# A change to a kernel

A Trainium2 kernel in raw Bass. Each change is traced through the code before it is run; then its result is given, and at the end why.

## The inputs

From the reference program:

~~~python
D_MODEL = 1024
BATCH = 1
SEQ = 256
DEPTH = 1
A_HEADS = 8
A_HEAD_DIM = 64
A_WIDTH = A_HEADS * A_HEAD_DIM
MOBA_BLOCK = 256
MOBA_TOPK = 3
MOBA_QCHUNK = 128
M_HEADS = 4
M_HEAD_DIM = 128
M_WIDTH = M_HEADS * M_HEAD_DIM
M_CONV = 4
M_CHUNK = 64
N_EXPERTS = 32
TOP_K = 4
D_FF = 1024
SWIGLU_LIMIT = 7.0
SWIGLU_ALPHA = 1.702
MOE_BLOCK = 256
ROPE_THETA = 10000.0
EPS = 1e-6
NEG = -1e30
IN_SIZES = (A_WIDTH, A_WIDTH, A_WIDTH, M_WIDTH, M_WIDTH, M_WIDTH, M_WIDTH, M_HEADS, M_HEADS, D_MODEL, D_MODEL)
IN_SPLITS = tuple(sum(IN_SIZES[:i + 1]) for i in range(len(IN_SIZES) - 1))
IN_COLS = sum(IN_SIZES)
kernel_name = 'hybrid_moba_mlstm_moe_block'
_drawn_inputs = setup_inputs
def setup_inputs(seed: int = 0) -> dict:
    key = jax.random.key(seed)
    ks = jax.random.split(key, 18)
    f32 = jnp.float32
    L = DEPTH
    def nrm(k, shape, scale):
        return jax.random.normal(k, shape, f32) * scale
    return {
        'x': nrm(ks[0], (BATCH, SEQ, D_MODEL), 1.0),
        'norm_mix_w': 1.0 + nrm(ks[1], (L, D_MODEL), 0.02),
        'w_in': nrm(ks[2], (L, D_MODEL, IN_COLS), D_MODEL ** -0.5),
        'm_conv_w': nrm(ks[3], (L, M_CONV, 2 * M_WIDTH), M_CONV ** -0.5),
        'm_conv_b': nrm(ks[4], (L, 2 * M_WIDTH), 0.01),
        'm_gate_bias': jnp.concatenate([nrm(ks[5], (L, M_HEADS), 0.1),
                                        3.0 + 3.0 * jax.random.uniform(ks[6], (L, M_HEADS), f32)], axis=-1),
        'm_head_norm_w': 1.0 + nrm(ks[7], (L, M_WIDTH), 0.02),
        'w_branch': nrm(ks[8], (L, A_WIDTH + M_WIDTH, D_MODEL), A_WIDTH ** -0.5),
        'w_out': nrm(ks[9], (L, D_MODEL, D_MODEL), D_MODEL ** -0.5),
        'norm_ffn_w': 1.0 + nrm(ks[10], (L, D_MODEL), 0.02),
        'w_router': nrm(ks[11], (L, D_MODEL, N_EXPERTS), D_MODEL ** -0.5),
        'b_router': nrm(ks[12], (L, N_EXPERTS), 0.01),
        'w_mlp1': nrm(ks[13], (L, N_EXPERTS, D_MODEL, 2 * D_FF), D_MODEL ** -0.5),
        'b_mlp1': nrm(ks[14], (L, N_EXPERTS, 2 * D_FF), 0.01),
        'w_mlp2': nrm(ks[15], (L, N_EXPERTS, D_FF, D_MODEL), D_FF ** -0.5),
        'b_mlp2': nrm(ks[16], (L, N_EXPERTS, D_MODEL), 0.01),
        'norm_final_w': 1.0 + nrm(ks[17], (D_MODEL,), 0.02),
    }
def setup_inputs(seed=0):
    import zlib
    import numpy as np
    out = dict(_drawn_inputs(seed))
    spreads = {}
    factors = {'m_conv_b': 3.531,
     'm_head_norm_w': 2.82,
     'b_mlp1': 8.0,
     'b_mlp2': 8.0,
     'norm_final_w': 2.869}
    for name, (base, spread) in spreads.items():
        noise = np.random.default_rng([zlib.crc32(name.encode()), seed]).standard_normal(out[name].shape)
        drawn = base * np.exp(spread * noise) if base else spread * noise
        out[name] = __import__('jax').numpy.asarray(drawn.astype(out[name].dtype))
    for name, factor in factors.items():
        out[name] = (out[name] * factor).astype(out[name].dtype)
    return out
~~~

## The kernel

This version passes the check below. Parts that the changes do not touch are left out, as marked.

~~~python
from contextlib import ExitStack
import numpy as np
import concourse.bass as bass
# ... lines 4 to 9 stand in the diff
AX = mybir.AxisListType.X
P = 128
S = 256
TT = S // P
D = 1024
KB = D // P
AH, ADH = 8, 64
MH, MDH = 4, 128
AW = AH * ADH
MW = MH * MDH
CONV = 4
E = 32
TOPK = 4
FF = 1024
C = 64
# ... lines 25 to 30 stand in the diff
O_MI = 3 * AW + 4 * MW
O_G = O_MI + 2 * MH
SLICES = ["mq", "mk", "mv", "aq", "ak", "av", "mo", "ga0", "ga1", "gm0", "gm1"]
# ... lines 34 to 39 left out
Q_OUT = Q_BRANCH + 4
Q_MOE = Q_OUT + 4
ITEMS = E + S * TOPK // C
PER_EXPERT = 12
# ... lines 44 to 46 left out
SLOTS = [(q + MIX_RING - 1) % MIX_RING for q in range(Q_MOE - 1)] + [MIX_RING]
SLOTS += list(range(MIX_RING + 1, RING)) + SLOTS[Q_BRANCH:Q_MOE]
assert sorted(SLOTS[Q_MOE:]) == list(range(RING))
# ... lines 50 to 58 stand in the diff
    c[:, K_ID:K_ID + P] = np.eye(P)
    inv = np.float32(10000.0) ** (-np.arange(0, ADH, 2, dtype=np.float32) / np.float32(ADH))
    for t in range(TT):
        ang = (p + P * t).astype(np.float32)[:, None] * inv[None, :].astype(np.float32)
        c[:, K_COS + ADH * t:K_COS + ADH * (t + 1)] = np.tile(np.cos(ang), 2)
        c[:, K_SIN + 32 * t:K_SIN + 32 * (t + 1)] = np.sin(ang)
    c[:, K_MASK:K_MASK + P] = np.where(p[None, :] <= p[:, None], 0.0, NEG)
    c[:, K_MASKT:K_MASKT + P] = np.where(p[:, None] <= p[None, :], 0.0, NEG)
    c[:, K_LOWER:K_LOWER + P] = p[:, None] < p[None, :]
    c[:, K_ONES:K_ONES + P] = 1.0
# ... lines 69 to 74 stand in the diff
def build(nc, x, norm_mix_w, w_in, m_conv_w, m_conv_b, m_gate_bias, m_head_norm_w, w_branch, w_out,
          norm_ffn_w, w_router, b_router, w_mlp1, b_mlp1, w_mlp2, b_mlp2, norm_final_w, table, out):
    with ExitStack() as ctx:
        def sb(name, shape, dt=F32):
            return ctx.enter_context(nc.sbuf_tensor(name, shape, dt))
        def sem(name):
            return ctx.enter_context(nc.semaphore(name))
        base = -(-nc.sbuf_base // 32) * 32
        ring = sb("ring", [P, RING, SLOT])
        cst = sb("cst", [P, K_END])
# ... lines 85 to 97 left out
        wr = sb("wr", [P, KB, E])
        brt = sb("brt", [P, E])
        st = sb("st", [P, 16])
        pre_at = -(-nc.sbuf_base // 32) * 32
        pre = sb("pre", [P, 2 * MH, S + 3])
# ... lines 103 to 115 left out
        sgm = sb("sgm", [P, TT, D])
        hm_at = -(-nc.sbuf_base // 32) * 32
# ... lines 118 to 131 left out
        wffn = smo[:, :, :].rearrange("p t n -> p (t n)")
        wfin = wm[:, :, :, :].rearrange("p h b s -> p (h b s)")[:, 0:D]
# ... lines 134 to 140 stand in the diff
        ylo = (yalo, ymlo)
        ohi = [nc.alloc_sbuf_tensor_at(f"out_hi{j}", [P, 2, D], F32R, offset=at)
               for j, at in enumerate((gr_at, qk_at, mqk_at, vaug_at))]
# ... lines 144 to 149 left out
        mx8 = sb("mx8", [P, TT, 16])
        pos = sb("pos", [P, TT, E + 1])
        gate = sb("gate", [P, TT, E + 1])
        cnt = sb("cnt", [1, 5, E])
# ... lines 154 to 169 stand in the diff
        B = [ctx.enter_context(nc.psum_tensor(f"bank{i}", [P, N], F32)) for i in range(8)]
        s_wffn = sem("norm_ffn_w_in")
        s_x, s_cst, s_rows = sem("x_in"), sem("constants_in"), sem("rows_in")
        s_small, s_small2, s_wr = sem("small_in"), sem("late_small_in"), sem("router_in")
        landed = [sem(f"slot{i}_landed") for i in range(RING)]
        slots_used = sem("slots_used")
        hi_ready, hi_used, lo_ready = sem("w_hi_ready"), sem("w_hi_used"), sem("w_lo_ready")
# ... lines 177 to 183 stand in the diff
        rows_turned, cols_ready = sem("rows_turned"), sem("cols_ready")
        xT_turned, xT_even, xT_odd = sem("xT_turned"), sem("xT_even"), sem("xT_odd")
# ... lines 186 to 199 left out
        branched, gated_br, merged = sem("branched"), sem("gated_branch"), sem("merged")
        mg_turned, mgT_ready, mixed, resid = sem("merged_turned"), sem("mergedT_ready"), sem("mixed"), sem("resid")
        logits_done, router = sem("logits_done"), sem("router")
        rexp = sem("router_exp")
        opened, gated_zero, yw_zero, b2_in, lgT_ready = (sem("opened"), sem("gated_zero"), sem("y_zero"), sem("b_mlp2_in"),
# ... lines 205 to 217 stand in the diff
        logit_sum = sem("logit_sum")
        zeros = sem("zeros")
        warmed, neg_top, chosen, gates_ready = sem("warmed"), sem("neg_top"), sem("chosen"), sem("gates_ready")
        out_sem = sem("out_stored")
        ident = cst[:, K_ID:K_ID + P]
        ones = cst[:, K_ONES:K_ONES + P]
        def wcol(i):
            return cols[:, i:i + 1]
        NORM_MIX, NORM_FFN, CONV_W, CONV_B, HEAD_W = 0, 8, 16, 48, 56
# ... lines 227 to 243 left out
        def _(sp):
            for t in range(TT):
                sp.dma_start(xs[:, t, :], x[0, t * P:(t + 1) * P, :]).then_inc(s_x, 16)
            sp.dma_start(cst[:, K_ID:K_ID + P], table[:, K_ID:K_ID + P]).then_inc(s_ident, 16)
# ... lines 248 to 253 stand in the diff
                src = w_in2[k0:k0 + HALF * P, c:c + N].rearrange("(k p) n -> p k n", p=P)
                sp.dma_start(raw(u), src).then_inc(landed[slot_of(u)], 16)
            for q0, w in ((Q_BRANCH, w_branch2), (Q_OUT, w_out2)):
                for j in range(4):
                    sp.wait_ge(slots_used, min(q0 + j - MIX_RING + 1, Q_BRANCH))
                    dst = ring[:, slot_of(q0 + j), :].rearrange("p (b n) -> p b n", b=2)
                    src = w[2 * P * j:2 * P * (j + 1), :].rearrange("(b p) n -> p b n", p=P)
                    sp.dma_start(dst, src).then_inc(landed[slot_of(q0 + j)], 16)
            def expert(e, freed):
                for i, at in enumerate(PAIRS):
                    sp.wait_ge(slots_used, freed(2 * i + 1))
# ... lines 265 to 272 left out
                    sp.dma_start(dst, src).then_inc(landed[at], 16)
            expert(0, lambda k: (Q_OUT, Q_OUT, Q_MOE)[k // 4])
            sp.wait_ge(tabled, 1)
            with sp.Fori(1, E) as e:
                before = sp.value_load(first_item[0:1, bass.ds(e, 1)], min_val=1, max_val=ITEMS - 1)
                expert(e, lambda k: before * PER_EXPERT + (Q_MOE - PER_EXPERT + k + 1))
            sp.wait_ge(out_sem, 16 * TT)
        @block.gpsimd
        def _(pool):
            pool.memset(warm[:, 1:2], 1.0).then_inc(pads, 1)
            pool.memset(pre[:, :, 0:3], 0.0).then_inc(pads, 1)
# ... lines 284 to 303 stand in the diff
            act.dma_start(rows[8:16, :], norm_ffn_w[0].rearrange("(a b) -> a b", b=P)).then_inc(s_rows, 16)
            act.dma_start(rows[16:48, :], m_conv_w[0].rearrange("j (a b) -> (j a) b", b=P)).then_inc(s_rows, 16)
# ... lines 306 to 309 left out
            for g in range(2):
                act.dma_start(gbias[:, g:g + 1], m_gate_bias[0, g * MH:(g + 1) * MH].rearrange("(h a) -> h a", a=1))\
# ... lines 312 to 319 stand in the diff
                          .then_inc(sumsq, 1)
                    act.wait_ge(meansq, TT * i + t + 1)
                    nc.scalar.activation(st[:, 4 + t:5 + t], st[:, 2 + t:3 + t], ACT.Sqrt).then_inc(root, 1)
            def take(name, outs, func=ACT.Copy):
                n = SLICES.index(name)
                act.wait_ge(slots_used, 2 * n + 2)
# ... lines 326 to 331 left out
            def split(*units):
                for u in units:
# ... lines 334 to 337 left out
                    nc.scalar.activation(hi_flat(u), ring[:, slot_of(u), :], ACT.Copy).then_inc(hi_ready, 1)
# ... lines 339 to 343 left out
            for k in (2, 3, 6, 7):
                act.wait_ge(xT_turned, k // 2 + 1)
                nc.scalar.activation(xhi[:, k, :], B[4 + k // 2][:, (k % 2) * S:(k % 2 + 1) * S], ACT.Copy,
                                     scale=wcol(NORM_MIX + k)).then_inc(xh_odd, 1)
# ... lines 348 to 350 left out
            nc.scalar.activation(wgh[:, :, 0:2 * 32].rearrange("p k (g m) -> p k g m", g=2)[:, :, :, 0:MH],
                                 wgate[:, :, :].rearrange("p k (g m) -> p k g m", g=2), ACT.Copy).then_inc(gate_hi, 1)
            split(2, 3)
            act.wait_ge(grow, 4)
            nc.scalar.activation(gr[:, 3, :], gr[:, 2, :], ACT.Exp, scale=-1.0).then_inc(gexp, 1)
# ... lines 356 to 358 left out
            def first_tap(g):
                act.wait_ge(taken["mk" if g else "mq"], 2)
                act.wait_ge(pads, 3)
                for b in range(MH * g, MH * (g + 1)):
                    nc.scalar.activation(mqk[:, b, :], pre[:, b, CONV - 1:CONV - 1 + S], ACT.Identity,
                                         scale=wcol(CONV_W + 2 * MH * (CONV - 1) + b), bias=wcol(CONV_B + b))\
# ... lines 365 to 407 left out
            def take_pT(h):
# ... lines 409 to 411 left out
                nc.scalar.activation(pt[:, h % 4, :], B[4 + h % 4][:, 0:3 * P], ACT.Copy).then_inc(pT_ready, 1)
# ... lines 413 to 436 left out
            act.dma_start(wffn, norm_ffn_w[0:1, :].broadcast_to([P, D])).then_inc(s_wffn, 16)
            act.wait_ge(apv, 4)
            act.dma_start(wfin, norm_final_w.rearrange("(a d) -> a d", a=1).broadcast_to([P, D]))\
               .then_inc(s_small2, 16)
            for t in range(TT):
                for b in range(2):
# ... lines 443 to 450 stand in the diff
                                     B[5 + 2 * t][:, :].rearrange("p (k s) -> p k s", k=4), ACT.Copy).then_inc(xT_odd, 1)
            preload(ACT.Exp)
# ... lines 453 to 455 left out
            def take_xg(ready):
                act.wait_ge(gath, ready)
                nc.scalar.activation(xg.rearrange("p (s q) -> p s q", s=ROWS),
                                     B[6][:, :].rearrange("p (q s) -> p s q", s=ROWS), ACT.Copy).then_inc(xg_out, 1)
# ... lines 460 to 473 stand in the diff
                act.wait_ge(normed, t + 1)
                act.dma_start(out[0, t * P:(t + 1) * P, :], xn[:, t, :]).then_inc(out_sem, 16)
# ... lines 476 to 481 stand in the diff
            def turn():
                pe.wait_ge(xn_ready, TT)
                for k in range(KB):
# ... lines 485 to 496 left out
            def project(n, between=None):
                if n >= 2:
                    pe.wait_ge(taken[SLICES[n - 2]], 2)
                for u in (2 * n, 2 * n + 1):
# ... lines 501 to 529 left out
                    last.then_inc(slots_used, 1)
# ... lines 531 to 536 left out
            nc.tensor.transpose(B[0][:, 0:60], rows[:, :], ident[0:60, 0:60]).then_inc(rows_turned, 1)
# ... lines 538 to 646 left out
            def turn_merged(t):
                for k in range(KB):
                    if k % 4 == 0:
                        pe.wait_ge(merged, 2 * t + k // 4 + 1)
# ... lines 651 to 654 left out
            for c in range(2 * TT):
# ... lines 656 to 680 left out
                else:
                    last.then_inc(slots_used, 4)
            for c in range(2 * TT):
# ... lines 684 to 688 left out
                for part in range(3):
# ... lines 690 to 693 left out
                    for k in range(KB):
# ... lines 695 to 702 left out
                        last = mm(B[(c + 2) % 4][:, :], y[:, k, :], w[:, k % 2, n * N:(n + 1) * N],
                                  start=(part == 0 and k == 0), stop=(part == 2 and k == KB - 1))
                if c < 2 * TT - 1:
                    last.then_inc(mixed, 1)
                else:
# ... lines 708 to 714 stand in the diff
            pe.wait_ge(xT_odd, 2)
            for a in range(2):
                for j in range(4):
                    last = mm(B[4][j * E:(j + 1) * E, 0:S], wr[:, 2 * j + a, :], xnT[:, 2 * j + a, :],
                              start=(a == 0), stop=(a == 1), skip_group_check=True)
            last.then_inc(logits_done, 1)
            pe.wait_ge(lgT_ready, 1)
# ... lines 722 to 728 stand in the diff
            mm(B[4][0:1, 0:E], ones[:, 0:1], sel[0], start=True, stop=False)
            mm(B[4][0:1, 0:E], ones[:, 0:1], sel[1], start=False, stop=True).then_inc(counted, 1)
            mm(B[6][:, 0:E], lower, sel[0], start=True, stop=True)
            mm(B[6][:, E:2 * E], lower, sel[1], start=True, stop=False)
            mm(B[6][:, E:2 * E], ones, sel[0], start=False, stop=True).then_inc(ranked, 1)
            def gather(ready):
                pe.wait_ge(onehot, ready)
                for t in range(TT):
                    for g in range(2):
# ... lines 738 to 787 stand in the diff
                        for g in range(2):
                            last = mm(B[4 + u][g * C:(g + 1) * C, :], xgT[:, k % 4, k // 4, :],
                                      ring[:, q, u * FF + g * N:u * FF + (g + 1) * N],
                                      start=False, stop=(k == KB - 1), skip_group_check=True)
                    if k % 2:
                        last.then_inc(slots_used, 2)
                scatter(scat)
                gather(2 * i + 4)
                pe.wait_ge(act_ready, i + 1)
                for j in range(4):
                    last = nc.tensor.transpose(B[7 if j < 2 else 4][:, (j % 2) * P:(j % 2 + 1) * P],
                                               actv[:, j * P:(j + 1) * P], ident)
                    if j == 1:
# ... lines 801 to 807 stand in the diff
                    q = PAIRS[4 + h]
                    pe.wait_ge(landed[q], e * 16 + 16 * (loads_before(Q_MOE + KB + 2 * h) + 1))
                    for j in range(4):
                        for g in range(2):
                            last = mm(B[7][g * C:(g + 1) * C, :], actT[:, j, h * C:(h + 1) * C],
                                      ring[:, q + j // 2, (j % 2) * D + g * N:(j % 2) * D + (g + 1) * N],
# ... lines 814 to 820 stand in the diff
        @block.vector
        def _(dve):
            v = nc.vector
            def norm(i, t):
                n = TT * i + t + 1
                dve.wait_ge(sumsq, n)
                v.tensor_scalar(st[:, 2 + t:3 + t], st[:, t:t + 1], 1.0 / D, EPS, ALU.mult, ALU.add).then_inc(meansq, 1)
# ... lines 828 to 835 left out
            for t in range(TT):
                norm(0, t)
                v.tensor_scalar(xn[:, t, :], xs[:, t, :], st[:, 6 + t:7 + t], None, ALU.mult).then_inc(xn_ready, 1)
# ... lines 839 to 846 left out
            for half in range(2):
                for k in (4 * half, 4 * half + 1):
                    dve.wait_ge(xT_turned, k // 2 + 1)
                    src = B[4 + k // 2][:, (k % 2) * S:(k % 2 + 1) * S]
                    v.tensor_scalar(xhi[:, k, :], src, wcol(NORM_MIX + k), None, ALU.mult).then_inc(xh_even, 1)
                for k in range(4 * half, 4 * half + 4):
# ... lines 853 to 858 left out
                    v.scalar_tensor_tensor(out=xlo[:, k, :], in0=src, scalar=wcol(NORM_MIX + k),
                                           in1=xhi[:, k, :].bitcast(F32), op0=ALU.mult, op1=ALU.subtract).then_inc(xlow, 1)
# ... lines 861 to 863 left out
            v.tensor_tensor(wgl[:, :, 0:2 * 32].rearrange("p k (g m) -> p k g m", g=2)[:, :, :, 0:MH],
                            wgate[:, :, :].rearrange("p k (g m) -> p k g m", g=2),
                            wgh[:, :, 0:2 * 32].bitcast(F32).rearrange("p k (g m) -> p k g m", g=2)[:, :, :, 0:MH],
                            ALU.subtract).then_inc(gate_lo, 1)
# ... lines 868 to 871 left out
            v.tensor_scalar(gr[:, 0, :], B[4][0:MH, 0:S], gbias[:, 0:1], None, ALU.add).then_inc(grow, 1)
            dve.wait_ge(f_moved, 1)
            v.tensor_scalar(gr[:, 1, :], gr[:, 1, :], gbias[:, 1:2], None, ALU.add).then_inc(grow, 1)
            dve.wait_ge(grow, 2)
            v.tensor_scalar(gr[:, 2, :], gr[:, 1, :], -1.0, None, ALU.mult).then_inc(grow, 1)
# ... lines 877 to 880 left out
            v.tensor_scalar(gr[:, 3, :], gr[:, 3, :], 1.0, None, ALU.add).then_inc(grow, 1)
            dve.wait_ge(gexp, 2)
            v.scalar_tensor_tensor(out=gr[:, 4, :], in0=gr[:, 1, :], scalar=0.0, in1=gr[:, 3, :],
                                   op0=ALU.min, op1=ALU.subtract).then_inc(grow, 1)
            dve.wait_ge(grow, 6)
            v.tensor_tensor_scan(gr[:, 2, :], gr[:, 4, :], gr[:, 4, :], 0.0, ALU.add, ALU.bypass).then_inc(grow, 1)
            dve.wait_ge(grow, 7)
            v.tensor_tensor(gr[:, 5, :], gr[:, 0, :], gr[:, 2, :], ALU.subtract).then_inc(grow, 1)
# ... lines 889 to 891 left out
            v.tensor_scalar(gr[:, 6, :], gr[:, 4, :], -1.0, None, ALU.mult).then_inc(grow, 1)
            v.scalar_tensor_tensor(out=gr[:, 7, :], in0=gr[:, 2, :], scalar=-1.0, in1=gr[:, 4, :],
                                   op0=ALU.mult, op1=ALU.subtract).then_inc(grow, 1)
            def convolve(g):
                dve.wait_ge(tap, MH * (g + 1))
                for j in range(CONV - 2, -1, -1):
                    for b in range(MH * g, MH * (g + 1)):
# ... lines 899 to 901 left out
                        v.scalar_tensor_tensor(out=mqk[:, b, :], in0=pre[:, b, j:j + S], scalar=w,
                                               in1=mqk[:, b, :], op0=ALU.mult, op1=ALU.add).then_inc(conv, 1)
# ... lines 904 to 987 left out
            v.tensor_tensor(h8, h8, hs[:, 3, :, :].rearrange("p t h -> p (t h)").unsqueeze(2).broadcast_to([P, 8, MDH]),
                            ALU.mult).then_inc(ym, 1)
            dve.wait_ge(ym, 2)
            dve.wait_ge(taken["mo"], 2)
            v.tensor_tensor(hall, hall, smo[:, :, :].rearrange("p t n -> p (t n)"), ALU.mult).then_inc(ym, 1)
            lows(15)
            mask = cst[:, K_MASK:K_MASK + P]
            def head_max(h):
                dve.wait_ge(scored, h + 1)
                o = B[4 + h % 4]
                for t in range(TT):
                    d = o[:, 2 * P * t:2 * P * t + P]
                    v.tensor_tensor(d, d, mask, ALU.add).then_inc(masked, 1)
                dve.wait_ge(masked, 2 * h + 2)
                for t in range(TT):
                    lo, hi = (0, P) if t == 0 else (P, 3 * P)
                    v.tensor_reduce(am[:, h, 0, t:t + 1], o[:, lo:hi], AX, ALU.max).then_inc(smax, 1)
                dve.wait_ge(smax, 2 * h + 2)
                v.tensor_scalar(am[:, h, 1, :], am[:, h, 0, :], -ADH ** -0.5, None, ALU.mult).then_inc(nsmax, 1)
# ... lines 1007 to 1014 left out
            def take_yaT(j):
                dve.wait_ge(apv, j + 1)
                src = B[4 + 2 * (j % 2)][:, 0:S]
                v.tensor_copy(yhi[:, j, :], src).then_inc(yhi_ready, 1)
                dve.wait_ge(yhi_ready, (0, 0, MH, MH)[j] + j + 1)
                v.tensor_tensor(yalo[:, j, :], src, yhi[:, j, :].bitcast(F32), ALU.subtract).then_inc(yaT_ready, 1)
# ... lines 1021 to 1028 left out
            for b in range(MH):
                dve.wait_ge(ym_turned, MH // 2)
                src = B[4 + b // 2 * 2 + 1][:, (b % 2) * S:(b % 2 + 1) * S]
                v.tensor_scalar(yhi[:, MH + b, :], src, wcol(HEAD_W + b), None, ALU.mult).then_inc(yhi_ready, 1)
                dve.wait_ge(yhi_ready, 2 + b + 1)
# ... lines 1034 to 1046 left out
            def take_merged_lo(t):
                for b in range(2):
                    dve.wait_ge(mgT_ready, 2 * t + b + 1)
                    v.tensor_tensor(mlo[t][:, 4 * b:4 * b + 4, :], B[4 + 2 * t + b][:, :].rearrange("p (k s) -> p k s", k=4),
                                    mhi[t][:, 4 * b:4 * b + 4, :].bitcast(F32), ALU.subtract).then_inc(mlo_ready, 1)
            dve.wait_ge(taken["gm1"], 2)
            for c in range(2 * TT):
# ... lines 1054 to 1056 left out
                else:
                    dve.wait_ge(slots_used, Q_OUT)
                cut = slice(n * N, (n + 1) * N)
                v.tensor_tensor(sga[:, t, cut], B[2 - 2 * (c % 2)][:, :], sga[:, t, cut], ALU.mult).then_inc(gated_br, 1)
                v.tensor_tensor(sgm[:, t, cut], B[2 - 2 * (c % 2) + 1][:, :], sgm[:, t, cut], ALU.mult).then_inc(gated_br, 1)
                dve.wait_ge(gated_br, 2 * c + 2)
                v.tensor_tensor(mg[:, t, cut], sga[:, t, cut], sgm[:, t, cut], ALU.add).then_inc(merged, 1)
                if c < 2:
                    lows(26 + 2 * c, 27 + 2 * c)
# ... lines 1066 to 1080 stand in the diff
                                       op0=ALU.mult, op1=ALU.mult).then_inc(xn_ready, 1)
                dve.wait_ge(xT_turned, 4 + 2 * t + 1)
                v.tensor_copy(xnT[:, 0:4, t * P:(t + 1) * P], B[4 + 2 * t][:, :].rearrange("p (k s) -> p k s", k=4))\
                 .then_inc(xT_even, 1)
            for c in range(2 * TT):
# ... lines 1086 to 1091 stand in the diff
            dve.wait_ge(logits_done, 2)
            v.tensor_reduce(lg[:, :, 5, :], B[5][:, 0:TT * P].rearrange("p (t j e) -> p t e j", t=TT, j=4), AX, ALU.add)\
             .then_inc(logit_sum, 1)
# ... lines 1095 to 1102 left out
            v.tensor_scalar(mx8[:, :, 8:9], mx8[:, :, 0:1], -1.0, None, ALU.mult).then_inc(neg_top, 1)
# ... lines 1104 to 1110 left out
            v.tensor_scalar(cnt[:, 0, :], B[4][0:1, 0:E], C + 0.5, 1.0, ALU.is_gt, ALU.add).then_inc(count_step, 1)
            v.tensor_scalar(cnt[:, 1, :], B[4][0:1, 0:E], 2 * C + 0.5, None, ALU.is_gt).then_inc(count_step, 1)
            v.tensor_scalar(cnt[:, 2, :], B[4][0:1, 0:E], 3 * C + 0.5, None, ALU.is_gt).then_inc(count_step, 1)
            dve.wait_ge(count_step, 3)
            v.tensor_tensor(cnt[:, 0, :], cnt[:, 0, :], cnt[:, 1, :], ALU.add).then_inc(count_step, 1)
            dve.wait_ge(count_step, 4)
            v.tensor_tensor(cnt[:, 0, :], cnt[:, 0, :], cnt[:, 2, :], ALU.add).then_inc(count_step, 1)
            dve.wait_ge(count_step, 5)
            v.tensor_tensor_scan(cnt[:, 3, :], cnt[:, 0, :], cnt[:, 0, :], 0.0, ALU.add, ALU.bypass).then_inc(count_step, 1)
            v.memset(first_item[:, 0:1], 0).then_inc(count_step, 1)
            dve.wait_ge(count_step, 7)
            v.tensor_copy(first_item[:, 1:E + 1], cnt[:, 3, :]).then_inc(firsts, 1)
            v.tensor_scalar(first_item[:, E + 1:E + 2], cnt[:, 3, E - 1:E], 1.0, None, ALU.add).then_inc(firsts, 1)
            dve.wait_ge(ranked, 1)
            for t in range(TT):
                v.scalar_tensor_tensor(out=pos[:, t, 0:E], in0=B[6][:, t * E:(t + 1) * E], scalar=1.0,
                                       in1=lg[:, t, 1, :], op0=ALU.add, op1=ALU.mult).then_inc(pos_step, 1)
            dve.wait_ge(pos_step, 2)
            v.tensor_scalar(pos[:, :, 0:E], pos[:, :, 0:E], -1.0, None, ALU.add).then_inc(pos_ready, 1)
            v.memset(pos[:, :, E:E + 1], -1.0).then_inc(pos_ready, 1)
            v.memset(gate[:, :, E:E + 1], 0.0).then_inc(pos_ready, 1)
# ... lines 1132 to 1136 left out
            def one_hots(e, i):
                places, at = place(e, i)
                for t in range(TT):
                    v.tensor_scalar(oneh[:, t, :], places, at[t], None, ALU.is_equal).then_inc(onehot, 1)
            def take_xgT(ready):
                dve.wait_ge(xg_turned, ready)
# ... lines 1143 to 1148 left out
            v.tensor_tensor(lg[:, :, 4, :], lg[:, :, 2, :], lg[:, :, 1, :], ALU.mult).then_inc(router, 1)
            dve.wait_ge(router, 1)
            v.tensor_reduce(mx8[:, :, 9:10].rearrange("p t a -> p (t a)"), lg[:, :, 4, :], AX, ALU.add).then_inc(router, 1)
            dve.wait_ge(router, 2)
            v.reciprocal(mx8[:, :, 10:11], mx8[:, :, 9:10]).then_inc(router, 1)
            dve.wait_ge(router, 3)
# ... lines 1155 to 1163 stand in the diff
                            cst[0:1, K_IOTA:K_IOTA + ITEMS].unsqueeze(2).broadcast_to([1, ITEMS, E]), ALU.is_le)\
             .then_inc(count_step, 1)
            dve.wait_ge(count_step, 8)
            v.tensor_reduce(item_sum[:, 0:ITEMS], spread, AX, ALU.add).then_inc(count_step, 1)
            dve.wait_ge(count_step, 9)
            v.tensor_copy(item_expert[:, 0:ITEMS], item_sum[:, 0:ITEMS]).then_inc(tabled, 1)
            dve.wait_ge(gt_turned, 1)
            v.tensor_copy(gatedT, B[5][:, 0:S]).then_inc(gT_ready, 1)
            take_xgT(1)
            dve.wait_ge(tabled, 1)
            items = dve.value_load(first_item[0:1, E:E + 1], min_val=1, max_val=ITEMS - 1)
            with dve.Fori(0, items) as i:
                e = dve.value_load(item_expert[0:1, bass.ds(i, 1)], min_val=0, max_val=E)
                places, at = place(e, i)
# ... lines 1178 to 1203 stand in the diff
                    cut = slice(n * N, (n + 1) * N)
                    v.tensor_tensor(xs[:, t, cut], B[2 * t + n][:, :], xs[:, t, cut], ALU.add).then_inc(resid, 1)
            dve.wait_ge(s_small2, 16)
            for t in range(TT):
                norm(2, t)
                v.scalar_tensor_tensor(out=xn[:, t, :], in0=xs[:, t, :], scalar=st[:, 6 + t:7 + t], in1=wfin,
                                       op0=ALU.mult, op1=ALU.mult).then_inc(normed, 1)
_INS = ["x", "norm_mix_w", "w_in", "m_conv_w", "m_conv_b", "m_gate_bias", "m_head_norm_w", "w_branch", "w_out",
        "norm_ffn_w", "w_router", "b_router", "w_mlp1", "b_mlp1", "w_mlp2", "b_mlp2", "norm_final_w"]
# ... lines 1213 to 1219 stand in the diff
        arrays[f"in_{name}_dram"] = a
        args.append(nc.dram_tensor(f"in_{name}_dram", a.shape, mybir.dt.from_np(a.dtype), kind="ExternalInput").ap())
# ... lines 1222 to 1228 left out
~~~

## The check

Each version is built for the chip and then run in the instruction-level simulator with its race detector on. The run must end, and the outputs must be finite and agree with the reference within bounds. A version can fail by a data race, a semaphore race, a deadlock, NaN or inf, wrong values, a read of memory that it has not written, or a refusal by the build. The simulator fills memory that was never written with NaN and refuses most reads of bytes that still belong to an earlier tile.

## Change 1, to the kernel above

~~~diff
--- before.py
+++ after.py
@@ -4,6 +4,7 @@
 from concourse import mybir
 F32 = mybir.dt.float32
 F32R = mybir.dt.float32r
+BF16 = mybir.dt.bfloat16
 I32 = mybir.dt.int32
 ALU = mybir.AluOpType
 ACT = mybir.ActivationFunctionType
@@ -25,6 +26,8 @@
 NR = S // C
 LIMIT = 7.0
 ALPHA = 1.702
+SIG_TOP = float(np.float32(1.0) / (np.float32(1.0) + np.exp(-np.float32(ALPHA) * np.float32(LIMIT))))
+PIECES = 3
 EPS = 1e-6
 NEG = -1e30
 N = 512
@@ -50,9 +53,9 @@
 PAIRS = [SLOTS[Q_MOE + k] for k in range(0, PER_EXPERT, 2)]
 assert all(SLOTS[Q_MOE + 2 * i + 1] == at + 1 for i, at in enumerate(PAIRS))
 ROWS = 4
-K_ID, K_COS, K_SIN = 0, 128, 256
-K_MASK, K_MASKT, K_LOWER, K_ONES = 320, 448, 576, 704
-K_IOTA, K_SEL, K_END = 832, 1088, 1600
+K_ID, K_GATE, K_COS, K_SIN = 0, 128, 130, 258
+K_MASK, K_MASKT, K_LOWER, K_ONES = 322, 450, 578, 706
+K_IOTA, K_SEL, K_ROW, K_END = 834, 1090, 1602, 1636
 def constants():
     c = np.zeros((P, K_END), np.float32)
     p = np.arange(P)
@@ -69,6 +72,8 @@
     c[:, K_IOTA:K_IOTA + S] = np.arange(S)
     for h in range(MH):
         c[h, K_SEL + P * h:K_SEL + P * (h + 1)] = 1.0
+    for e in range(E):
+        c[[e, E + e, 2 * E + e], K_ROW + e] = 1.0
     return c
 def slot_of(q):
     return SLOTS[q]
@@ -134,7 +139,6 @@
         wgh = nc.alloc_sbuf_tensor_at("w_gate_hi", [P, KB, P], F32R, offset=sgm_at)
         wgl = nc.alloc_sbuf_tensor_at("w_gate_lo", [P, KB, P], F32R, offset=sgm_at + 4 * KB * P)
         lgT = rt[:, 0, 0:S]
-        b1row = pre[0:1, :, :].rearrange("p a s -> p (a s)")[:, 0:2 * FF]
         yhi = nc.alloc_sbuf_tensor_at("yhi", [P, 2 * MH, S], F32R, offset=pre_at)
         yalo = nc.alloc_sbuf_tensor_at("yalo", [P, 4, S], F32R, offset=rt_at)
         ymlo = nc.alloc_sbuf_tensor_at("ymlo", [P, MH, S], F32R, offset=hm_at)
@@ -154,16 +158,24 @@
         first_item = sb("first_item", [1, E + 2], I32)
         item_expert = sb("item_expert", [1, ITEMS + 1], I32)
         item_sum = sb("item_sum", [1, ITEMS + 1])
+        b1p = sb("b1p", [PIECES * E, 2 * FF], BF16)
+        row_of = sb("row_of", [PIECES * E, C], BF16)
+        y_at = -(-nc.sbuf_base // 32) * 32
+        y_room = sb("y_room", [P, 2, N])
+        y_hi = nc.alloc_sbuf_tensor_at("moe_y_hi", [P, N], F32R, offset=y_at)
+        y_lo = nc.alloc_sbuf_tensor_at("moe_y_lo", [P, N], F32R, offset=y_at + 4 * N)
+        ohT = nc.alloc_sbuf_tensor_at("one_hot_T", [P, TT, P], F32R, offset=hm_at + 4 * S)
+        b2t = sb("b2t", [P, N])
+        slot_gate = sb("slot_gate", [P, 1])
+        b1raw = sgm[0:PIECES * E, :, :].rearrange("p t n -> p (t n)")
         moe = sga[:, :, :].rearrange("p t n -> p (t n)")
         moe2 = sgm[:, :, :].rearrange("p t n -> p (t n)")
         xgT = moe[:, 0:N].rearrange("p (j g s) -> p j g s", j=4, g=2)
         xg = moe2[:, 3 * N:4 * N]
-        glu = moe[:, N:2 * N]
         lin = moe[:, 2 * N:3 * N]
         actv = moe[:, 3 * N:4 * N]
         sig = moe2[:, 0:N]
         actT = moe2[:, N:2 * N].rearrange("p (j c) -> p j c", j=4)
-        yw = moe2[:, 2 * N:3 * N]
         oneh = hm[:, :, 0, 0:C]
         gated = hm[:, :, 1, :]
         gatedT = smo[:, 0, 0:S]
@@ -177,7 +189,7 @@
         s_ident, gate_pad, gate_hi, gate_lo = sem("ident_in"), sem("w_gate_padded"), sem("w_gate_hi"), sem("w_gate_lo")
         s_gate = sem("w_gate_in")
         mlo_ready = sem("merged_lo")
-        yhi_ready = sem("y_hi_ready")
+        yhi_ready = sem("mixer_y_hi_ready")
         xh_even, xh_odd, xlow = sem("x_hi_even"), sem("x_hi_odd"), sem("x_lo")
         sumsq, meansq, root, rstd = sem("sumsq"), sem("meansq"), sem("root"), sem("rstd")
         xn_ready = sem("xn_ready")
@@ -205,13 +217,15 @@
                                                         sem("logitsT_ready"))
         firsts = sem("first_items")
         ranked, pos_ready, counted, tabled = sem("ranked"), sem("pos_ready"), sem("counted"), sem("tabled")
-        b1_in, b1_free = sem("b1_in"), sem("b1_free")
+        b1_in, b1_step, b1_ready = sem("b1_in"), sem("b1_step"), sem("b1_pieces")
+        row_ready, biased = sem("bias_row_ready"), sem("biased")
         onehot, gath, xg_out, xg_turned, xg_ready = (sem("onehot"), sem("gathered"), sem("xg_out"), sem("xg_turned"),
                                                       sem("xg_ready"))
         gated_ready, gt_turned, gT_ready = sem("gated_ready"), sem("gates_turned"), sem("gatedT_ready")
-        glu_ready, lin_ready, sig_ready, act_ready = sem("glu_ready"), sem("lin_ready"), sem("sigmoid_ready"), sem("act_ready")
+        lin_ready, sig_ready, act_ready = sem("lin_ready"), sem("sigmoid_ready"), sem("act_ready")
+        gate_summed = sem("slot_gate_ready")
         turned_a, turned_b, actT_a, actT_b = sem("act_turned_a"), sem("act_turned_b"), sem("actT_a_ready"), sem("actT_b_ready")
-        yw_ready, scat, normed = sem("y_ready"), sem("scattered"), sem("normed")
+        yh_ready, yl_ready, scat, normed = sem("y_hi_ready"), sem("y_lo_ready"), sem("scattered"), sem("normed")
         rope_step, diag_half, router_step = sem("rope_step"), sem("diag_half"), sem("router_step")
         count_step, pos_step, glin = sem("count_step"), sem("pos_step"), sem("glu_times_lin")
         last_rows, last_scat = sem("last_rows"), sem("last_scattered")
@@ -248,6 +262,9 @@
             for u in range(Q_BRANCH):
                 if u == 3:
                     sp.dma_start(cst[:, K_ID + P:K_END], table[:, K_ID + P:K_END]).then_inc(s_cst, 16)
+                if u == 5:
+                    sp.dma_start(wr[:, :, :], w_router[0].rearrange("(k p) n -> p k n", p=P)).then_inc(s_wr, 16)
+                    sp.dma_start(brt[:, :], b_router[0:1, :].broadcast_to([P, E])).then_inc(s_wr, 16)
                 if u >= MIX_RING:
                     sp.wait_ge(slots_used, u - MIX_RING + 1)
                 c, k0 = COL[SLICES[u // 2]], (u % 2) * HALF * P
@@ -284,20 +301,9 @@
             pool.memset(vaug[:, :, :, MDH:MDH + 1], 1.0).then_inc(pads, 1)
             pool.memset(wgh[:, :, :].bitcast(F32), 0.0).then_inc(gate_pad, 1)
             pool.memset(wgl[:, :, :].bitcast(F32), 0.0).then_inc(gate_pad, 1)
-            pool.dma_start(wr[:, :, :], w_router[0].rearrange("(k p) n -> p k n", p=P)).then_inc(s_wr, 16)
-            pool.dma_start(brt[:, :], b_router[0:1, :].broadcast_to([P, E])).then_inc(s_wr, 16)
-            pool.wait_ge(merged, 2 * TT)
-            pool.memset(yw, 0.0).then_inc(yw_zero, 1)
-            pool.wait_ge(yw_zero, 1)
-            for g in range(2):
-                pool.dma_start(yw[g * C:g * C + E, :], b_mlp2[0, :, g * N:(g + 1) * N]).then_inc(b2_in, 16)
-            pool.wait_ge(slots_used, Q_MOE)
-            pool.dma_start(b1row, b_mlp1[0, 0:1, :]).then_inc(b1_in, 16)
-            pool.wait_ge(tabled, 1)
-            with pool.Fori(1, E) as e:
-                before = pool.value_load(first_item[0:1, bass.ds(e, 1)], min_val=1, max_val=ITEMS - 1)
-                pool.wait_ge(b1_free, before)
-                pool.dma_start(b1row, b_mlp1[0, bass.ds(e, 1), :]).then_inc(b1_in, 16)
+            pool.memset(y_hi[:, :].bitcast(F32), 0.0).then_inc(yw_zero, 1)
+            pool.memset(y_lo[:, :].bitcast(F32), 0.0).then_inc(yw_zero, 1)
+            pool.memset(b2t[:, :], 0.0).then_inc(yw_zero, 1)
         @block.scalar
         def _(act):
             act.dma_start(rows[0:8, :], norm_mix_w[0].rearrange("(a b) -> a b", b=P)).then_inc(s_rows, 16)
@@ -312,8 +318,11 @@
                    .then_inc(s_small, 16)
             def preload(func):
                 nc.scalar.activation(warm[:, 0:1], warm[:, 1:2], func).then_inc(warmed, 1)
-            def norm_root(i):
-                for t in range(TT):
+            def norm_root(i, between=(None, None)):
+                for t in range(TT):
+                    if t and between[0]:
+                        between[0]()
+                        between[1]()
                     if i:
                         act.wait_ge(resid, 2 * TT * (i - 1) + 2 * (t + 1))
                         nc.scalar.activation(xn[:, t, :], xs[:, t, :], ACT.Square, accum_out=st[:, t:t + 1])\
@@ -443,8 +452,19 @@
                     act.wait_ge(mg_turned, 2 * t + b + 1)
                     src = B[4 + 2 * t + b][:, :].rearrange("p (k s) -> p k s", k=4)
                     nc.scalar.activation(mhi[t][:, 4 * b:4 * b + 4, :], src, ACT.Copy).then_inc(mgT_ready, 1)
+            act.wait_ge(merged, 2 * TT)
+            for part in range(PIECES):
+                act.dma_start(b1raw[part * E:(part + 1) * E, :], b_mlp1[0]).then_inc(b1_in, 16)
+            act.wait_ge(yw_zero, 3)
+            for g in range(2):
+                act.dma_start(b2t[g * C:g * C + E, :], b_mlp2[0, :, g * N:(g + 1) * N]).then_inc(b2_in, 16)
+            def b1_piece(part, ready):
+                act.wait_ge(b1_step, ready)
+                rows_of = slice(0, (PIECES, 2, 1)[part] * E)
+                nc.scalar.activation(b1p[rows_of, :], b1raw[rows_of, :], ACT.Copy).then_inc(b1_ready, 1)
             preload(ACT.Sqrt)
-            norm_root(1)
+            b1_piece(0, 1)
+            norm_root(1, (lambda: b1_piece(1, 2), lambda: b1_piece(2, 3)))
             for t in range(TT):
                 act.wait_ge(xT_turned, 4 + 2 * t + 2)
                 nc.scalar.activation(xnT[:, 4:8, t * P:(t + 1) * P],
@@ -460,14 +480,15 @@
             take_xg(1)
             items = act.value_load(first_item[0:1, E:E + 1], min_val=1, max_val=ITEMS - 1)
             with act.Fori(0, items) as i:
-                act.wait_ge(glu_ready, i + 1)
-                nc.scalar.activation(sig, glu, ACT.Sigmoid, scale=ALPHA).then_inc(sig_ready, 1)
+                act.wait_ge(slots_used, i * PER_EXPERT + (Q_MOE + KB))
+                nc.scalar.activation(sig, B[4][:, :], ACT.Sigmoid, scale=ALPHA).then_inc(sig_ready, 1)
                 take_xg(i + 2)
                 act.wait_ge(turned_b, i + 1)
                 nc.scalar.activation(actT[:, 2:4, :], B[4][:, 0:2 * P].rearrange("p (j c) -> p j c", j=2), ACT.Copy)\
                   .then_inc(actT_b, 1)
+                act.wait_ge(gate_summed, i + 1)
                 act.wait_ge(slots_used, i * PER_EXPERT + (Q_MOE + PER_EXPERT))
-                nc.scalar.activation(yw, B[7][:, :], ACT.Copy).then_inc(yw_ready, 1)
+                nc.scalar.activation(y_hi[:, :], B[7][:, :], ACT.Copy, scale=slot_gate[:, 0:1]).then_inc(yh_ready, 1)
             preload(ACT.Sqrt)
             norm_root(2)
             for t in range(TT):
@@ -476,6 +497,7 @@
         @block.tensor
         def _(pe):
             mm = nc.tensor.matmul
+            tables = cst[:, K_MASK:K_MASK + S]
             def keep_warm(n, table):
                 for _ in range(n):
                     mm(B[7][:, 0:S], table[:, 0:P], table[:, 0:S], start=True, stop=True)
@@ -708,7 +730,7 @@
                     last.then_inc(slots_used, 4)
                 if c == 0:
                     turn_merged(1)
-            keep_warm(8, cst)
+            keep_warm(8, tables)
             turn_tile(1)
             pe.wait_ge(s_wr, 16 * 2)
             pe.wait_ge(xT_even, 2)
@@ -722,7 +744,7 @@
             for t in range(TT):
                 last = nc.tensor.transpose(B[5][:, t * P:(t + 1) * P], lgT[:, t * P:(t + 1) * P], ident)
             last.then_inc(logits_done, 1)
-            keep_warm(3, cst)
+            keep_warm(3, tables)
             pe.wait_ge(chosen, 1)
             sel = [lg[:, t, 1, :] for t in range(TT)]
             lower = cst[:, K_LOWER:K_LOWER + P]
@@ -738,50 +760,68 @@
                         last = mm(B[6][g * C:(g + 1) * C, :], oneh[:, t, :], xn[:, t, g * N:(g + 1) * N],
                                   start=(t == 0), stop=(t == TT - 1), skip_group_check=True)
                 last.then_inc(gath, 1)
+            def turn_router_gates(ready):
+                pe.wait_ge(gated_ready, ready)
+                for t in range(TT):
+                    last = nc.tensor.transpose(B[5][:, t * P:(t + 1) * P], gated[:, t, :], ident)
+                last.then_inc(gt_turned, 1)
             def turn_gates(ready):
                 pe.wait_ge(gated_ready, ready)
                 for t in range(TT):
-                    last = nc.tensor.transpose(B[5][:, t * P:(t + 1) * P], gated[:, t, :], ident)
+                    last = mm(B[5][:, t * (P + TT):(t + 1) * (P + TT)], gated[:, t, :], cst[:, K_ID:K_ID + P + TT],
+                              start=True, stop=True)
                 last.then_inc(gt_turned, 1)
             def turn_rows(ready):
                 pe.wait_ge(xg_out, ready)
                 for j in range(4):
                     last = nc.tensor.transpose(B[6][:, j * P:(j + 1) * P], xg[:, j * P:(j + 1) * P], ident)
                 last.then_inc(xg_turned, 1)
-            def scatter(done):
+            def scatter_b2():
                 for t in range(TT):
                     for g in range(2):
                         for c in range(2):
                             o = c * C
-                            last = mm(B[2 * t + g][o:o + C, :], gatedT[g * C:(g + 1) * C, t * P + o:t * P + o + C],
-                                      yw[g * C:(g + 1) * C, :], start=False, stop=False, skip_group_check=True)
+                            mm(B[2 * t + g][o:o + C, :], gatedT[g * C:(g + 1) * C, t * P + o:t * P + o + C],
+                               b2t[g * C:(g + 1) * C, :], start=False, stop=False, skip_group_check=True)
+            def scatter(done):
+                for t in range(TT):
+                    for y in (y_hi, y_lo):
+                        for g in range(2):
+                            last = mm(B[2 * t + g][:, :], ohT[g * C:(g + 1) * C, t, :], y[g * C:(g + 1) * C, :],
+                                      start=False, stop=False, skip_group_check=True)
                     last.then_inc(done, 1)
-            keep_warm(3, cst)
+            keep_warm(3, tables)
             pe.wait_ge(pos_ready, 1)
             gather(2)
-            turn_gates(2)
+            turn_router_gates(2)
             turn_rows(1)
-            keep_warm(3, cst)
+            keep_warm(3, tables)
             pe.wait_ge(b2_in, 32)
-            pe.sem_inc(yw_ready, 1)
+            pe.wait_ge(yw_zero, 3)
+            pe.sem_inc(yh_ready, 1)
+            pe.sem_inc(yl_ready, 1)
             pe.wait_ge(opened, 2 * TT)
+            pe.wait_ge(gT_ready, 1)
+            scatter_b2()
+            pe.wait_ge(b1_ready, PIECES)
             pe.wait_ge(tabled, 1)
             items = pe.value_load(first_item[0:1, E:E + 1], min_val=1, max_val=ITEMS - 1)
             with pe.Fori(0, items) as i:
                 e = pe.value_load(item_expert[0:1, bass.ds(i, 1)], min_val=0, max_val=E - 1)
                 pe.wait_ge(gT_ready, i + 1)
-                pe.wait_ge(b1_in, 16 * e + 16)
+                pe.wait_ge(row_ready, i + 1)
                 for u in range(2):
                     for g in range(2):
-                        last = mm(B[4 + u][g * C:(g + 1) * C, :], ones[0:1, 0:C],
-                                  b1row[0:1, u * FF + g * N:u * FF + (g + 1) * N], start=True, stop=False,
+                        last = mm(B[4 + u][g * C:(g + 1) * C, :], row_of[:, :],
+                                  b1p[:, u * FF + g * N:u * FF + (g + 1) * N], start=True, stop=False,
                                   skip_group_check=True)
-                last.then_inc(b1_free, 1)
+                last.then_inc(biased, 1)
                 pe.wait_ge(xg_ready, i + 1)
                 for k in range(KB):
                     q = slot_of(Q_MOE + k)
                     if k == 1:
-                        pe.wait_ge(yw_ready, i + 1)
+                        pe.wait_ge(yh_ready, i + 1)
+                        pe.wait_ge(yl_ready, i + 1)
                     if k % 2 == 0:
                         pe.wait_ge(landed[q], e * 16 + 16 * (loads_before(Q_MOE + k) + 1))
                     for u in range(2):
@@ -801,7 +841,7 @@
                         last.then_inc(turned_a, 1)
                 last.then_inc(turned_b, 1)
                 turn_rows(i + 2)
-                turn_gates(2 * i + 4)
+                turn_gates(3 * i + 5)
                 pe.wait_ge(actT_a, i + 1)
                 pe.wait_ge(actT_b, i + 1)
                 for h in range(2):
@@ -814,7 +854,8 @@
                                       start=(j == 0 and h == 0), stop=(j == 3 and h == 1), skip_group_check=True)
                     last.then_inc(slots_used, 2)
             pe.wait_ge(gT_ready, items + 1)
-            pe.wait_ge(yw_ready, items + 1)
+            pe.wait_ge(yh_ready, items + 1)
+            pe.wait_ge(yl_ready, items + 1)
             pe.sem_inc(last_rows, 1)
             pe.wait_ge(last_rows, 1)
             scatter(last_scat)
@@ -1066,15 +1107,26 @@
                 if c == 2:
                     take_merged_lo(0)
             take_merged_lo(1)
+            def b1_rest(part):
+                dve.wait_ge(b1_ready, part + 1)
+                rows_of = slice(part * E, 2 * E)
+                v.tensor_tensor(b1raw[rows_of, :], b1raw[rows_of, :], b1p[rows_of, :], ALU.subtract).then_inc(b1_step, 1)
             for t in range(TT):
                 for n in range(2):
                     c = 2 * t + n
                     cut = slice(n * N, (n + 1) * N)
+                    if c == 2:
+                        b1_rest(0)
                     if c < 2 * TT - 1:
                         dve.wait_ge(mixed, c + 1)
                     else:
                         dve.wait_ge(slots_used, Q_MOE)
                     v.tensor_tensor(xs[:, t, cut], B[(c + 2) % 4][:, :], xs[:, t, cut], ALU.add).then_inc(resid, 1)
+                    if c == 0:
+                        dve.wait_ge(b1_in, 16 * PIECES)
+                        v.tensor_scalar(b1raw[:, FF:2 * FF], b1raw[:, FF:2 * FF], 1.0, None, ALU.add).then_inc(b1_step, 1)
+                    if c == 2:
+                        b1_rest(1)
                 norm(1, t)
                 dve.wait_ge(s_wffn, 16)
                 v.scalar_tensor_tensor(out=xn[:, t, :], in0=xs[:, t, :], scalar=st[:, 6 + t:7 + t], in1=wffn,
@@ -1086,6 +1138,7 @@
                 v.memset(B[c][:, :], 0.0).then_inc(opened, 1)
             dve.wait_ge(ymT_ready, MH)
             v.memset(gated, 0.0).then_inc(gated_zero, 1)
+            v.memset(ohT[:, :, :].bitcast(F32), 0.0).then_inc(gated_zero, 1)
             dve.wait_ge(s_wr, 16 * 2)
             dve.wait_ge(logits_done, 1)
             v.tensor_copy(lgT, B[4][:, 0:S]).then_inc(lgT_ready, 1)
@@ -1155,9 +1208,13 @@
             v.tensor_tensor(gate[:, :, 0:E], lg[:, :, 4, :], mx8[:, :, 10:11].broadcast_to([P, TT, E]), ALU.mult)\
              .then_inc(gates_ready, 1)
             dve.wait_ge(gates_ready, 1)
-            dve.wait_ge(gated_zero, 1)
+            dve.wait_ge(gated_zero, 2)
             for g in range(2):
                 v.tensor_copy(gated[:, :, g * C:g * C + E], gate[:, :, 0:E]).then_inc(gated_ready, 1)
+            def bias_row(e):
+                v.tensor_copy(row_of[:, :], cst[0:PIECES * E, bass.ds(e + K_ROW, 1)].broadcast_to([PIECES * E, C]))\
+                 .then_inc(row_ready, 1)
+            v.tensor_copy(row_of[:, :], cst[0:PIECES * E, K_ROW:K_ROW + 1].broadcast_to([PIECES * E, C])).then_inc(row_ready, 1)
             spread = qk[0:1, :, :, :].rearrange("p a t n -> p (a t n)")[:, 0:ITEMS * E].rearrange("p (i e) -> p i e", e=E)
             dve.wait_ge(mg_turned, 2 * TT)
             v.tensor_tensor(spread, cnt[:, 3, :].unsqueeze(1).broadcast_to([1, ITEMS, E]),
@@ -1178,26 +1235,38 @@
                 dve.wait_ge(gt_turned, i + 1)
                 for t in range(TT):
                     v.tensor_scalar(gated[:, t, :].rearrange("p (g s) -> p g s", g=2),
-                                    places.unsqueeze(1).broadcast_to([P, 2, C]), at[t],
-                                    gate[:, t, bass.ds(e, 1)], ALU.is_equal, ALU.mult).then_inc(gated_ready, 1)
+                                    places.unsqueeze(1).broadcast_to([P, 2, C]), at[t], None, ALU.is_equal)\
+                     .then_inc(gated_ready, 1)
+                v.tensor_copy(cst[:, K_GATE:K_GATE + TT], gate[:, :, bass.ds(e, 1)].rearrange("p t a -> p (t a)"))\
+                 .then_inc(gated_ready, 1)
                 dve.wait_ge(gath, i + 1)
-                one_hots(dve.value_load(item_expert[0:1, bass.ds(i + 1, 1)], min_val=0, max_val=E), i + 1)
+                after_this = dve.value_load(item_expert[0:1, bass.ds(i + 1, 1)], min_val=0, max_val=E)
+                one_hots(after_this, i + 1)
+                dve.wait_ge(biased, i + 1)
+                bias_row(after_this)
                 dve.wait_ge(slots_used, i * PER_EXPERT + (Q_MOE + KB))
-                v.tensor_scalar(glu, B[4][:, :], LIMIT, None, ALU.min).then_inc(glu_ready, 1)
-                v.tensor_scalar(lin, B[5][:, :], LIMIT, -LIMIT, ALU.min, ALU.max).then_inc(lin_ready, 1)
-                dve.wait_ge(glu_ready, i + 1)
+                v.tensor_scalar(lin, B[5][:, :], LIMIT + 1.0, 1.0 - LIMIT, ALU.min, ALU.max).then_inc(lin_ready, 1)
                 dve.wait_ge(lin_ready, i + 1)
-                v.scalar_tensor_tensor(out=lin, in0=lin, scalar=1.0, in1=glu, op0=ALU.add, op1=ALU.mult)\
+                dve.wait_ge(sig_ready, i + 1)
+                v.scalar_tensor_tensor(out=lin, in0=sig, scalar=SIG_TOP, in1=lin, op0=ALU.min, op1=ALU.mult)\
                  .then_inc(glin, 1)
                 dve.wait_ge(glin, i + 1)
-                dve.wait_ge(sig_ready, i + 1)
-                v.tensor_tensor(actv.rearrange("p (s q) -> p q s", s=ROWS), lin.rearrange("p (q s) -> p q s", s=ROWS),
-                                sig.rearrange("p (q s) -> p q s", s=ROWS), ALU.mult).then_inc(act_ready, 1)
+                v.scalar_tensor_tensor(out=actv.rearrange("p (s q) -> p q s", s=ROWS),
+                                       in0=B[4][:, :].rearrange("p (q s) -> p q s", s=ROWS), scalar=LIMIT,
+                                       in1=lin.rearrange("p (q s) -> p q s", s=ROWS), op0=ALU.min, op1=ALU.mult)\
+                 .then_inc(act_ready, 1)
                 dve.wait_ge(turned_a, i + 1)
                 v.tensor_copy(actT[:, 0:2, :], B[7][:, 0:2 * P].rearrange("p (j c) -> p j c", j=2)).then_inc(actT_a, 1)
                 take_xgT(i + 2)
                 dve.wait_ge(gt_turned, i + 2)
-                v.tensor_copy(gatedT, B[5][:, 0:S]).then_inc(gT_ready, 1)
+                v.tensor_reduce(slot_gate[:, :], B[5][:, P:P + TT * (P + TT + 1)].rearrange("p (t s) -> p t s", t=TT)[:, :, 0],
+                                AX, ALU.add).then_inc(gate_summed, 1)
+                v.tensor_copy(ohT[:, :, :], B[5][:, 0:TT * (P + TT)].rearrange("p (t s) -> p t s", t=TT)[:, :, 0:P])\
+                 .then_inc(gT_ready, 1)
+                dve.wait_ge(gate_summed, i + 1)
+                dve.wait_ge(yh_ready, i + 2)
+                v.scalar_tensor_tensor(out=y_lo[:, :], in0=B[7][:, :], scalar=slot_gate[:, 0:1],
+                                       in1=y_hi[:, :].bitcast(F32), op0=ALU.mult, op1=ALU.subtract).then_inc(yl_ready, 1)
             for t in range(TT):
                 dve.wait_ge(last_scat, t + 1)
                 for n in range(2):
@@ -1213,7 +1282,7 @@
 def kernel(**inputs):
     import concourse.bacc as _bacc
     from concourse.bass_utils import run_bass_kernel_spmd as _run
-    nc = _bacc.Bacc("TRN2", target_bir_lowering=False, num_devices=1)
+    nc = _bacc.Bacc("TRN2", target_bir_lowering=False, num_devices=1, dynamic_dma_scratch_size=1024)
     arrays, args = {}, []
     for name in _INS:
         a = np.ascontiguousarray(inputs[name])
~~~

### Trace

1. The hunks, in order.
- Header and constants: `BF16`, `SIG_TOP` and `PIECES = 3` are added. The `cst` layout gains `K_GATE` (128..129) and `K_ROW` (1602..1635), with a one at rows e, 32+e and 64+e of column `K_ROW+e`.
- Buffers: `b1row`, `glu` and `yw` go. `b1p`, `row_of`, `y_hi`/`y_lo`, `ohT` (over `hm`), `b2t`, `slot_gate` and `b1raw` (over `sgm`) arrive.
- Semaphores: `b1_step`, `b1_ready`, `row_ready`, `biased`, `gate_summed`, `yh_ready` and `yl_ready` are new, and one mixer name is renamed.
- SP takes the `wr`/`brt` loads. Pool keeps only memsets.
- ACT loads `b1raw` and `b2t`, makes bf16 pieces before and inside `norm_root(1)`, takes the sigmoid from `B[4]` and scales `y_hi`.
- PE gets the bf16 bias matmul, the 130-column gate matmul into `B[5]`, `scatter_b2` and the hi/lo scatter.
- DVE gets the piece subtractions, the `ohT` memset, `bias_row`, the new SwiGLU, `slot_gate` and `y_lo`.
- The builder's DMA scratch is set to 1024.

2. Space and names. New bytes per partition are `b1p` 4096, `row_of` 128, `y_room` 4096, `b2t` 2048, `slot_gate` a few and `cst` 144, about 10.5 KiB. The total cannot be formed because allocations are left out, but the scratch is cut in the same change. `"y_hi_ready"` appears once, since the old holder became `"mixer_y_hi_ready"`. The printed Pool block issues no DMA any more.

3. Does `ohT` overlap `oneh` or `gated`? Taking `hm` as [2,4,128] floats, `oneh` is at 0..63 and 512..575, and `gated` is at 128..255 and 640..767. `ohT` starts at float 256 and holds 256, so it covers 256..511. Its memset follows `slots_used >= Q_MOE` and `ymT_ready >= MH`. DVE waits `gated_zero` 2 before the work that leads to `gT_ready`, so PE sees the zeros. No overlap.

4. Gate matmul. Block t occupies columns 130t..130t+129, its last two being the products with gate 0 and gate 1. The needed columns are 128 for t=0 and 130+129=259 for t=1. The view starts at 128 with pitch 131, giving 128 and 259. `ohT` takes 0..127 and 130..257. All 260 columns fit one bank, and the view ends at 390.

`gated_ready` is 2 after the router and gains 3 per trip: 5 at i=0, 8 at i=1, 3i+5 in general, equal to `turn_gates(3 * i + 5)`. The next write to `K_GATE` follows `gt_turned >= i+1`, after PE's previous read. The changed `keep_warm` calls read from `K_MASK`, away from `K_GATE`.

5. Banks in the item loop. Do ACT and DVE meet on `B[4]`? ACT reads it for `sig`, while DVE reads `B[5]` for `lin`. DVE reads `B[4]` only after `sig_ready >= i+1`. PE overwrites `B[4]` and `B[5]` after `act_ready >= i+1`.

On `B[7]`, ACT reads first and DVE waits `yh_ready >= i+2`. PE's next `B[7]` transpose lies behind `yl_ready >= i+1` at k=1. `B[5]` is rewritten by the next bias only after `gT_ready`, which follows both DVE reads in order. The Trainium skill, "PSUM — Partial Sum Buffer", requires such guards per bank and quadrant, and each pair has one.

6. Scatter. Trip 0 reads zeroed `y_hi`, `y_lo` and `ohT`. Trip i reads what trip i-1 wrote, and the final scatter waits for items+1 on `gT_ready`, `yh_ready` and `yl_ready`. PE's `sem_inc` gives each y semaphore its first count, before `opened`, `b1_ready` and the loop. ACT and DVE add theirs only after PE has advanced through trip 0, so no wait can be met by the wrong party. Each bank is fed by only one row half g. `scatter_b2` waits `b2_in`, `yw_zero`, `opened` and `gT_ready`.

7. Bias selector. `row_ready` is 1 before the loop and i+2 after trip i's copy. PE waits i+1, and DVE overwrites after `biased >= i+1`. After the last item `after_this` may be 32, so column 1634 is read, inside `K_END` 1636 and zero. The matmul contracts 96 bf16 rows, giving the sum of rows e, 32+e and 64+e of `b1p`. So the three row groups must hold the three pieces, one each.

8. Deadlock among the piece steps? The DMA waits `merged` 4 and gives `b1_in` 48. DVE adds 1 to the linear half at c=0, `b1_step` 1. ACT's piece 0 gives `b1_ready` 1. ACT's t=0 square needs only `resid` 2. `b1_rest(0)` gives step 2, piece 1 gives ready 2, `b1_rest(1)` gives step 3 and piece 2 gives ready 3. The chain ends, and `xg` is written over `sgm` only after piece 2, behind ACT's wait on `gath`. Whether `mhi`/`mlo` share `sgm` is in omitted lines.

9. Do the pieces carry the right values? Let b be the raw row and p1 = bf16(b).
- Piece 0 copies rows 0..95, so all of `b1p` is p1.
- `b1_rest(0)` has `slice(0, 64)`, so raw rows 0..63 become r1 = b - p1.
- Piece 1 copies rows 0..63, so `b1p` there is p2 = bf16(r1).
- `b1_rest(1)` has `slice(part * E, 2 * E)` = rows 32..63, so only those raw rows become r1 - p2.
- Piece 2 has `(PIECES, 2, 1)[2] * E` = 32, so it copies rows 0..31. Raw rows 0..31 still hold r1.

`b1p` rows 0..31 are therefore p2 again, rows 32..63 are p2, and rows 64..95 are p1. The third piece computed in rows 32..63 is never copied. The bias is p1 + 2·p2 instead of p1 + p2 + p3.

10. Size of the error. It is about p2. The linear half holds 1 + b1 near 1, where bf16 spacing is 2^-7 above 1 and 2^-8 below, so errors reach about 0.004, typically 0.002, for each expert and column on every item. That is about 0.1 percent of the linear factor, carried through the second matmul, averaged over experts and normalised: roughly 1e-3 or less in the output. The bounds are not printed. The kernel keeps fp32 expert weights and even splits y into hi and lo, which points to bounds near fp32 accuracy.

11. SwiGLU algebra. `min(sig, SIG_TOP)` equals the sigmoid of the clamped input. The linear clamp 8 and -6 matches the +1 placed in the bias. `min(B[4], 7)` completes the product. No extra fault arises there.

12. Weighing. Synchronisation and indices trace cleanly. The row mismatch of step 9 occurs on every schedule and stays finite. The forecast is wrong values, with the remaining doubt being whether loose bounds would hide an error of this size.

Verdict before the run: it gives wrong values (chance of passing: 23 in 100).

### Result

The version passed the check.

## Why change 1 passed

A near version failed with a data race:

~~~text
PsumBankConflict: PSUM bank conflict (core 0): PE WRITE(bank5) and the earlier DVE READ(bank5) both use PSUM bank 5, partitions 0-31, and nothing orders them: the earlier instruction is DVE instruction #324 and engine PE is only synchronized with DVE instructions through #323.
Prior Instruction I-2719 : DVE TensorReduce out=[dt.float32@slot_gate_set:[[1, 128], [1, 1]]] in=[dt.float32@bank5_set+128:[[512, 128], [131, 2]]] op=AluOpType.add axis=AxisListType.X  update:S[slot_gate_ready]++1
[cut]
~~~

From that version to this one:

~~~diff
--- before.py
+++ after.py
@@ -1260,8 +1260,8 @@
                 take_xgT(i + 2)
                 dve.wait_ge(gt_turned, i + 2)
+                v.tensor_reduce(slot_gate[:, :], B[5][:, P:P + TT * (P + TT + 1)].rearrange("p (t s) -> p t s", t=TT)[:, :, 0],
+                                AX, ALU.add).then_inc(gate_summed, 1)
                 v.tensor_copy(ohT[:, :, :], B[5][:, 0:TT * (P + TT)].rearrange("p (t s) -> p t s", t=TT)[:, :, 0:P])\
                  .then_inc(gT_ready, 1)
-                v.tensor_reduce(slot_gate[:, :], B[5][:, P:P + TT * (P + TT + 1)].rearrange("p (t s) -> p t s", t=TT)[:, :, 0],
-                                AX, ALU.add).then_inc(gate_summed, 1)
                 dve.wait_ge(gate_summed, i + 1)
                 dve.wait_ge(yh_ready, i + 2)
~~~

The place most easily broken is bank 5 at the end of a trip. PE's next trip waits `pe.wait_ge(gT_ready, i + 1)` and then writes the linear-half bias into `B[4 + u]`, which is bank 5 for `u = 1`. DVE reads `B[5]` twice before that, in `tensor_reduce` into `slot_gate` and in `tensor_copy` into `ohT`. Here the reduce comes first and the copy carries `gT_ready`, so PE's wait covers both reads.

The near version had the copy first. Its message says PE is synchronized with DVE only through #323, while the reduce is #324. The reduce's own `gate_summed` is waited on by ACT and DVE, and its effect reaches PE only through `yh_ready` and `yl_ready` at `k == 1`, after the bias. The PE write is likely that bias matmul, as the message gives only its bank.

The deciding rule, that nothing ordered the two bank accesses, comes from the message. The Trainium skill's "PSUM — Partial Sum Buffer" asks for a guard by bank × quadrant and calls the VectorE queue strict FIFO.

The pass means that the outputs stayed within bounds. It does not show that the bias pieces are exact.

On a chip. No chip run of this version is shown, and a pass in the simulator leaves that open.

The trace in hindsight. Step 10 went wrong. It estimated an output error of "1e-3 or less", noted that the bounds are not printed, and still assumed "bounds near fp32 accuracy" from the fp32 weights and the hi/lo split. Nothing printed supports that inference, and the small estimate was evidence towards a pass.

The arithmetic of step 9 recounts correctly, and the passing version has that fault. `slice(part * E, 2 * E)` with part 1 changes rows 32 to 63, while `(PIECES, 2, 1)[part] * E` with part 2 copies rows 0 to 31. `b1p` therefore sums to p1 + 2·p2. Its error is about |p2|, the size of plain bf16 rounding of the bias: at most 2^-8 just above 1 in the linear half. The pass shows that this was tolerated. The exact output error is not printed. A small slip is in step 2: its listed sizes add up to about 10,500 bytes, which is 10.3 KiB and not 10.5 KiB, and nothing in the forecast rests on it.

Step 5 did close the bank 5 risk, with "follows both DVE reads in order", but in one clause without quoting the reduce and the copy. Step 12 should have ranked that read as the riskiest access.

To carry over. When a second read of a PSUM bank by the same engine is added beside one whose increment releases the bank to TensorE, check that what TensorE waits on covers the last read too, for example an increment on that read or on a later compute instruction of that engine. A residual of bf16-rounding size should not be forecast as wrong values when the bounds are unknown.
